# A change to a kernel

A Trainium2 kernel in raw Bass. Each change is traced through the code before it is run; then its result is given, and at the end why.

## The inputs

From the reference program:

~~~python
D_MODEL = 1024
BATCH = 1
SEQ = 1024
DEPTH = 1
DEC_BATCH = 8
DEC_SEQ = 8
PAST_LEN = 8192
PAGE_SIZE = 128
MIX_WIDTH = D_MODEL
WIDTH_A = MIX_WIDTH // 2
WIDTH_B = MIX_WIDTH - WIDTH_A
CHUNK = 128
HEADS_A = 8
HEAD_DIM_A = WIDTH_A // HEADS_A
POOL_WINDOWS = (2, 4, 8, 16)
POOL_GROUPS = len(POOL_WINDOWS)
POOL_GROUP_DIM = WIDTH_B // POOL_GROUPS
POOL_HIST = max(POOL_WINDOWS) - 1
PROJ_WIDTH = 2 * WIDTH_A + WIDTH_B
N_MEM = 256
X_HEADS = 4
X_HEAD_DIM = D_MODEL // X_HEADS
N_EXPERT_GROUPS = 4
EXPERTS_PER_GROUP = 4
N_EXPERTS = N_EXPERT_GROUPS * EXPERTS_PER_GROUP
TOP_K_INNER = 2
D_EXPERT = D_MODEL // 4
EPS = 1e-6
kernel_name = "hymba_gmlp_pool_hmoe_step"
~~~

The reference program's inputs, by name, type and shape:

~~~text
x_prompt: float32 [1, 1024, 1024]
x_sample: float32 [8, 8, 1024]
cache_mem_k: float32 [1, 8, 256, 4, 256]
cache_mem_v: float32 [1, 8, 256, 4, 256]
state_pool: float32 [1, 8, 15, 512]
mem_prompt: float32 [1, 256, 1024]
g_mix: float32 [1, 1024]
w_in: float32 [1, 1024, 1536]
g_v: float32 [1, 512]
w_s: float32 [1, 8, 128, 128]
b_s: float32 [1, 8, 128]
w_pool: float32 [1, 4, 128, 128]
s_pool: float32 [1, 512]
w_out: float32 [1, 1024, 1024]
g_mem: float32 [1024]
g_xattn: float32 [1, 1024]
w_xq: float32 [1, 1024, 1024]
w_xk: float32 [1, 1024, 1024]
w_xv: float32 [1, 1024, 1024]
w_xo: float32 [1, 1024, 1024]
g_ffn: float32 [1, 1024]
w_group: float32 [1, 1024, 4]
b_group: float32 [1, 4]
w_router: float32 [1, 1024, 16]
b_router: float32 [1, 16]
w_gate: float32 [1, 16, 1024, 256]
w_up: float32 [1, 16, 1024, 256]
w_down: float32 [1, 16, 256, 1024]
g_final: float32 [1024]
~~~

## The kernel

This version passes the check below. Parts that the changes do not touch are left out, as marked.

~~~python
from contextlib import ExitStack
import numpy as np
import concourse.bass as bass
from concourse import mybir
F32 = mybir.dt.float32
I32 = mybir.dt.int32
BF16 = mybir.dt.bfloat16
F32R = mybir.dt.float32r
ALU = mybir.AluOpType
ACT = mybir.ActivationFunctionType
AX_X = mybir.AxisListType.X
ds = bass.ds
P = 128
# ... lines 14 to 29 left out
EG, EE = 4, 4
NE = EG * EE
# ... lines 32 to 35 left out
NTILE = (PAIRS + NE * (P - 1)) // P
MIN_TILES = -(-PAIRS // P)
ESZ = KC * 2 * FE + FC * D
NL2 = EG + NE
# ... lines 40 to 76 left out
def bcast(ap, n):
    return ap.rearrange("p (a o) -> p a o", o=1).to_broadcast([ap.shape[0], ap.shape[1], n])
def memory_block(nc, io, keep):
    with ExitStack() as ctx:
        sem = Sems(nc, keep["all"], "m")
        sb = lambda n, s, d=F32: ctx.enter_context(nc.sbuf_tensor("m_" + n, s, d))
# ... lines 83 to 114 left out
        def _(pool):
# ... lines 116 to 118 left out
            pool.affine_select(out=ident[:, :], in_=ident[:, :], compare_op=ALU.not_equal, fill=1.0, base=0,
                               pattern=[[-1, P]], channel_multiplier=1).then_inc(id_ok, 1)
            for m in range(MC):
                pool.wait_ge(sq_ok, m + 1)
                pool.tensor_scalar(st[:, 4 * m + 1:4 * m + 2], st[:, 4 * m:4 * m + 1], 1.0 / D, EPS, ALU.mult,
                                   ALU.add).then_inc(r_ok, 1)
# ... lines 125 to 144 left out
        def _(dve):
# ... lines 146 to 149 left out
            for m in range(MC):
                dve.wait_ge(tr_ok, m + 1)
                dve.tensor_tensor(hT[:, m, :, :], ps[:, 0:2, :].rearrange("p b (c t) -> p (b c) t", t=P),
                                  bcast(keep["gcol"][:, 0:KC], P), ALU.mult).then_inc(hT_ok, 1)
# ... lines 154 to 192 left out
    sb = lambda n, s: keep.update({n: ctx.enter_context(nc.sbuf_tensor("a_" + n, s, F32))})
# ... lines 194 to 215 left out
def mixing_block(nc, io, keep, x1_dram):
    with ExitStack() as ctx:
        sem = Sems(nc, keep["all"], "a")
        sb = lambda n, s, d=F32: ctx.enter_context(nc.sbuf_tensor("a_" + n, s, d))
# ... lines 220 to 270 left out
        def _(pool):
            pool.wait_ge(mix_ld, 16 * keep["mix_loads"])
            pool.affine_select(out=wsT[:, :, :], in_=wsT[:, :, :], compare_op=ALU.is_ge, fill=0.0, base=0,
                               pattern=[[0, HA], [1, P]], channel_multiplier=-1).then_inc(mask_ok, 1)
            pool.affine_select(out=wsTs[:, :, :], in_=wsTs[:, :, :], compare_op=ALU.is_ge, fill=0.0, base=0,
                               pattern=[[0, HA], [1, ROWS_S]], channel_multiplier=-1).then_inc(mask_ok, 1)
            def x_rms(t, like):
                c = 4 * (like % 2)
                pool.wait_ge(sq_ok, t + 1)
                pool.tensor_scalar(st[:, c + 1:c + 2], st[:, c:c + 1], 1.0 / D, EPS, ALU.mult, ALU.add).then_inc(mean_ok, 1)
# ... lines 281 to 286 left out
            def step(s, like):
                if like + 2 < NT:
                    x_rms(s + 2, like + 2)
                if like < NT:
                    pool.wait_ge(vsq_ok, s + 1)
                    pool.tensor_scalar(st[:, 9:10], st[:, 8:9], 1.0 / WA, EPS, ALU.mult, ALU.add).then_inc(vmean_ok, 1)
# ... lines 293 to 349 left out
        def _(dve):
# ... lines 351 to 356 left out
            def read_hT(t, like):
# ... lines 358 to 360 left out
                dve.tensor_tensor(hT[like % 2][:, :, :], ps[:, 0:2, :].rearrange("p b (c t) -> p (b c) t", t=P),
                                  bcast(gmix, P), ALU.mult).then_inc(hT_ok, 1)
# ... lines 363 to 365 left out
            def step(s, like):
# ... lines 367 to 376 left out
                if like >= 1:
# ... lines 378 to 380 left out
                    dve.tensor_tensor(catT[:, KC // 2:KC, :], ps[:, 6, :].rearrange("p (c t) -> p c t", t=P),
                                      bcast(spool, P), ALU.mult).then_inc(y_ok, 1)
# ... lines 383 to 394 left out
                if like >= 1:
# ... lines 396 to 400 left out
                    for h in range(2):
                        dve.wait_ge(out_ps, 2 * s - 1 + h)
                        half = xr[:, (like - 1) % 2, h * 512:(h + 1) * 512]
                        dve.tensor_tensor(half, half, ps[:, 7 if h == 0 else 5, :], ALU.add).then_inc(x1_ok, 1)
# ... lines 405 to 533 left out
def attention_block(nc, io, keep, x1_dram, y_dram):
    plan = attention_plan()
    PAIR = 2 * P
    SCALE = float(XD) ** -0.5
    with ExitStack() as ctx:
        sem = Sems(nc, keep["all"], "t")
        sb = lambda n, s, d=F32: ctx.enter_context(nc.sbuf_tensor("t_" + n, s, d))
# ... lines 541 to 597 left out
        def _(pool):
            pool.memset(qSm[:, :, :, :], 0.0).then_inc(zero_ok, 1)
            for n in range(NT):
                pool.wait_ge(sq_ok, n + 1)
                pool.tensor_scalar(st[:, 4 * n + 1:4 * n + 2], st[:, 4 * n:4 * n + 1], 1.0 / D, EPS, ALU.mult,
                                   ALU.add).then_inc(r_ok, 1)
# ... lines 604 to 662 left out
        def _(dve):
# ... lines 664 to 668 left out
            def softmax(k, scores, out, groups, wait, ok):
                dve.wait_ge(*wait)
                c, rows = 4 * (k % 4), out.shape[0]
                dve.tensor_reduce(sm[0:rows, 0, c:c + groups], scores, AX_X, ALU.max).then_inc(max_ok, 1)
# ... lines 673 to 677 left out
                return dve.tensor_tensor(out, out, bcast(sm[0:rows, 0, c:c + groups], NM), ALU.mult).then_inc(ok, 1)
            scale(0)
            for op, n, rot in plan:
                kind = op[0]
                bank = None if rot is None else ps[:, 2 + rot % 2, :]
                if kind == "th":
# ... lines 684 to 690 left out
                    dve.tensor_tensor(hT[:, :, j * P:(j + 1) * P], ps[:, 0:2, :].rearrange("p b (c t) -> p (b c) t", t=P),
                                      bcast(gx, P), ALU.mult).then_inc(t_ok, 1)
# ... lines 693 to 708 left out
                elif kind == "out":
# ... lines 710 to 712 left out
                    dve.tensor_tensor(x, x, bank, ALU.add).then_inc(rot_ok[rot % 2], 1)
                elif kind == "outs":
                    dve.wait_ge(done["outs"], n)
                    x = X[0:ROWS_S, TS, op[1] * 512:(op[1] + 1) * 512]
                    dve.tensor_tensor(x, x, bank[0:ROWS_S, :], ALU.add).then_inc(rot_ok[rot % 2], 1)
# ... lines 718 to 792 left out
                    pe.wait_ge(kv_ld[i % NRING], 16 * (i // NRING + 1))
                    if i == 0:
                        read_out(pe, lambda o: o[0] == "qst")
                    if i < NB:
                        kc = ring[:, i % NRING, :].rearrange("p (c m) -> p c m", c=KC)
                        for h in range(XH):
                            for dc in range(DC):
                                last = pe.matmul(ps[0:ROWS_S, 6 + h // 2, h % 2 * NM:(h % 2 + 1) * NM],
                                                 qSm[:, 2 * h + dc, i, :], kc[:, 2 * h + dc, :],
                                                 start=(i == 0 and h % 2 + dc == 0),
                                                 stop=(i == NB - 1 and h % 2 + dc == DC))
                    else:
                        b = i - NB
                        if b == 0:
                            read_out(pe, lambda o: o[0] == "tps")
                        vc = ring[:, i % NRING, :].rearrange("p (m n) -> p m n", m=MC)
                        for c in range(KC):
                            for mc in range(MC):
                                last = pe.matmul(bank[:, c * NL:(c + 1) * NL], vc[:, mc, c * P:(c + 1) * P],
                                                 pS[:, c // DC * MC + mc, b * NL:(b + 1) * NL], start=(mc == 0), stop=(mc == MC - 1))
                elif kind == "tps":
                    pe.wait_ge(ES_ok, 1)
                    for c in range(KC):
                        last = pe.transpose(bank[:, c * ROWS_S:(c + 1) * ROWS_S], ES[:, c * P:(c + 1) * P],
                                            ident[0:ROWS_S, 0:ROWS_S])
                elif kind == "outs":
                    if op[1] == 0:
                        read_out(pe, lambda o: o[0] == "kv" and o[1] >= NB)
                    for c in range(KC):
                        last = pe.matmul(bank[0:ROWS_S, :], oS[:, c, :], w_o[:, c, op[1] * 512:(op[1] + 1) * 512],
                                         start=(c == 0), stop=(c == KC - 1))
                last.then_inc(done[kind], 1)
def routing_buffers(nc, top, keep):
    def sb(name, shape):
        nonlocal top
        top -= -(-int(np.prod(shape[1:])) * 4 // 64) * 64
        keep[name] = nc.alloc_sbuf_tensor_at("r_" + name, shape, F32, offset=top)
    sb("gffn", [P, D])
    sb("wr", [P, KC, NL2])
    sb("brow", [1, NL2])
    sb("before", [P, P])
    sb("cst", [P, 4 + NT + NTILE + P])
    sb("tok", [P, 2, NT])
    keep["rc_ld"] = Sems(nc, keep["all"], "r")("c_ld")
def load_routing_buffers(sp, io, keep):
    consts = [(keep["gffn"][:, :], io["g_ffn"].to_broadcast([P, D])), (keep["wr"][:, :, :], io["w_r"]),
              (keep["brow"][:, :], io["b_r"]), (keep["before"][:, :], io["before"]),
              (keep["cst"][:, :], io["cst"].to_broadcast([P, 4 + NT + NTILE + P])), (keep["tok"][:, :, :], io["tok"])]
    for dst, src in consts:
        sp.dma_start(dst, src).then_inc(keep["rc_ld"], 16)
    keep["routing_loads"] = len(consts)
def routing_block(nc, io, keep, h_dram):
    with ExitStack() as ctx:
        sem = Sems(nc, keep["all"], "r")
        sb = lambda n, s, d=F32: ctx.enter_context(nc.sbuf_tensor("r_" + n, s, d))
        X, ps, ident, nhalf = keep["x"], keep["ps"], keep["ident"], keep["nhalf"]
        POS, WT, IDX, TAB = (keep[n] for n in ("pos", "wt", "idx", "tab"))
        K2 = 2 * NT
        NTHR = NT
        AHEAD, XB = 3, 3
        BT = lambda n: slice(6, 8) if n % 2 else slice(0, 2)
        gffn, wr, brow, before, cst, tok, c_ld = (keep[n] for n in ("gffn", "wr", "brow", "before", "cst", "tok", "rc_ld"))
        ones = sb("ones", [P, P])
        xs = sb("xs", [P, XB, D])
        hT = [sb(f"hT{i}", [P, KC, P]) for i in range(2)]
        junk = sb("junk", [P, D], BF16)
        st = sb("st", [P, 4 * NT])
        GL, EL = sb("GL", [P, NT, EG]), sb("EL", [P, NT, EG, EE])
        t4a, t4b, G1, d4, sel, sel2 = (sb(n, [P, NT, 4]) for n in ("t4a", "t4b", "G1", "d4", "sel", "sel2"))
        H = sb("H", [P, 2, NT, EE])
        m = {n: sb(n, [P, NT]) for n in ("gmax", "gsum", "gp", "km", "m1", "m2", "dm", "ex", "den", "rden")}
        prod = sb("prod", [P, NT, EG, EE])
        M = sb("M", [P, 2, NT, NE])
        Ms = sb("Ms", [P, NT, NE])
        tot = sb("tot", [P, NT, NE])
        run = sb("run", [P, NT + 1, NE])
        rank = sb("rank", [P, NT, NE])
        big = sb("big", [P, K2, P])
        cmp9 = sb("cmp9", [P, NE, NTHR])
        tl, ea, eb, base = (sb(n, [P, NE]) for n in ("tl", "ea", "eb", "base"))
        rk, bk, fl, rr, tt, pf = (sb(n, [P, K2]) for n in ("rk", "bk", "fl", "rr", "tt", "pf"))
        cmp8 = sb("cmp8", [P, K2, NTHR - 1])
        A = sb("A", [P, K2, NTILE])
        te = sb("te", [P, NTILE, NE])
        tef = sb("tef", [P, NTILE])
        first, started, used = sb("first", [P, NTILE]), sb("started", [P, NTILE]), sb("used", [P, NE])
        tt32 = sb("tt32", [P, NTILE, NTILE])
        ones_ok, h_st = sem("ones_ok"), sem("h_st", XB)
        sq_ok, r_ok, xs_ok, tr_ps, hT_ok, lg_ps, lg_ok = (
            sem(n) for n in ("sq_ok", "r_ok", "xs_ok", "tr_ps", "hT_ok", "lg_ps", "lg_ok"))
        step_ok, gd_ok, ge_ok, dm_ok, ex_ok, M_ok, cnt_ps, AB_ok, idx_ps = (
            sem(n) for n in ("step_ok", "gd_ok", "ge_ok", "dm_ok", "ex_ok", "M_ok", "cnt_ps", "AB_ok", "idx_ps"))
        tab_ok, lgT_ok, lgt_ps = sem("tab_ok"), sem("lgT_ok"), sem("lgt_ps")
        lgT = sb("lgT", [NL2, NT, P])
        tl0, row0 = sb("tl0", [P, 1]), sb("row0", [P, 1], I32)
        fall4 = cst[:, 0:4]
        thr = cst[:, 4:4 + NTHR]
        itile = cst[:, 4 + NTHR:4 + NTHR + NTILE]
        irow = cst[:, 4 + NTHR + NTILE:]
        block = ctx.enter_context(nc.Block())
        @block.sync
        def _(sp):
            for n in range(NT):
                sp.wait_ge(xs_ok, n + 1)
                sp.dma_start(h_dram[n * P:(n + 1) * P, :], xs[:, n % XB, :]).then_inc(h_st[n % XB], 16)
            for b in range(XB):
                sp.wait_ge(h_st[b], 16 * len(range(b, NT, XB)))
            sp.wait_ge(tab_ok, 1)
            row = sp.value_load(row0[0:1, 0:1], min_val=0, max_val=(NE - 1) * P)
            for p in range(3):
                sp.dma_start(keep["raw"][:, p, :], io["w_e"][ds(row, P), p * FC * D:(p + 1) * FC * D]).then_inc(
                    keep["w_ld"][p], 16)
        @block.gpsimd
        def _(pool):
            pool.memset(ones[:, :], 1.0).then_inc(ones_ok, 1)
            for n in range(NT):
                pool.wait_ge(sq_ok, n + 1)
                pool.tensor_scalar(st[:, 4 * n + 1:4 * n + 2], st[:, 4 * n:4 * n + 1], 1.0 / D, EPS, ALU.mult,
                                   ALU.add).then_inc(r_ok, 1)
                pool.wait_ge(r_ok, 2 * n + 1)
                pool.tensor_tensor(st[:, 4 * n + 2:4 * n + 3], st[:, 4 * n + 1:4 * n + 2], nhalf[:, :],
                                   ALU.pow).then_inc(r_ok, 1)
        @block.scalar
        def _(act):
            def square(n):
                if n:
                    act.wait_ge(sq_ok, n)
                act.activation(junk[:, :], X[:, n, :], ACT.Square, accum_out=st[:, 4 * n:4 * n + 1]).then_inc(sq_ok, 1)
            def copy_logits(n):
                act.wait_ge(lg_ps, n + 1)
                act.copy(lgT[:, n, :], ps[0:NL2, 2 + n % 3, 0:P]).then_inc(lgT_ok, 1)
            for n in range(AHEAD):
                square(n)
            for n in range(NT):
                if n + AHEAD < NT:
                    square(n + AHEAD)
                act.wait_ge(tr_ps, n + 1)
                if n >= 2:
                    act.wait_ge(lg_ps, n - 1)
                act.copy(hT[n % 2][:, :, :], ps[:, BT(n), :].rearrange("p b (c t) -> p (b c) t", t=P)).then_inc(hT_ok, 1)
                if n >= 2:
                    copy_logits(n - 2)
            copy_logits(NT - 2)
            copy_logits(NT - 1)
            act.wait_ge(gd_ok, 1)
            act.activation(t4b[:, :, :], d4[:, :, :], ACT.Exp).then_inc(ge_ok, 1)
            act.wait_ge(dm_ok, 1)
            act.activation(m["ex"][:, :], m["dm"][:, :], ACT.Exp).then_inc(ex_ok, 1)
        @block.tensor
        def _(pe):
            def logits(n):
                pe.wait_ge(hT_ok, n + 1)
                if n >= 3:
                    pe.wait_ge(lgT_ok, n - 2)
                out = ps[0:NL2, 2 + n % 3, 0:P]
                for c in range(KC):
                    pe.matmul(out, wr[:, c, :], hT[n % 2][:, c, :], start=(c == 0), stop=False)
                pe.matmul(out, brow[:, :], ones[0:1, :], start=False, stop=True).then_inc(lg_ps, 1)
            def turn_logits(n):
                pe.wait_ge(lgT_ok, n + 1)
                pe.transpose(ps[:, 5, n * NL2:(n + 1) * NL2], lgT[:, n, :], ident[0:NL2, 0:NL2]).then_inc(lgt_ps, 1)
            pe.wait_ge(c_ld, 16 * keep["routing_loads"])
            pe.wait_ge(ones_ok, 1)
            for n in range(NT):
                pe.wait_ge(xs_ok, n + 1)
                if n >= 2:
                    pe.wait_ge(hT_ok, n - 1)
# ... lines 960 to 972 left out
            pe.matmul(ps[:, 3, 0:NT * NE], before[:, :], Mf, start=True, stop=True)
            pe.matmul(ps[:, 4, 0:NT * NE], ones[:, :], Mf, start=True, stop=True).then_inc(cnt_ps, 1)
# ... lines 975 to 979 left out
        def _(dve):
# ... lines 981 to 989 left out
            def then(ins):
                count[0] += 1
                ins.then_inc(step_ok, 1)
                dve.wait_ge(step_ok, count[0])
            v, r = dve.tensor_tensor, dve.tensor_reduce
            dve.wait_ge(lgt_ps, NT)
            lg = ps[:, 5, 0:NT * NL2].rearrange("p (t n) -> p t n", n=NL2)
            dve.tensor_copy(EL[:, :, :, :].rearrange("p t g e -> p t (g e)"), lg[:, :, EG:NL2])
            then(dve.tensor_copy(GL[:, :, :], lg[:, :, 0:EG]))
            then(r(m["gmax"][:, :], GL[:, :, :], AX_X, ALU.max))
            v(d4[:, :, :], GL[:, :, :], bcast(m["gmax"][:, :], 4), ALU.subtract).then_inc(gd_ok, 1)
            f4 = fall4.rearrange("p (o n) -> p o n", o=1).to_broadcast([P, NT, 4])
            def first_of(out, x, top):
                then(v(t4a[:, :, :], x, bcast(top, 4), ALU.is_equal))
                then(v(t4a[:, :, :], t4a[:, :, :], f4, ALU.mult))
                then(r(m["km"][:, :], t4a[:, :, :], AX_X, ALU.max))
                then(v(out, t4a[:, :, :], bcast(m["km"][:, :], 4), ALU.is_equal))
            first_of(G1[:, :, :], GL[:, :, :], m["gmax"][:, :])
            dve.wait_ge(ge_ok, 1)
            then(r(m["gsum"][:, :], t4b[:, :, :], AX_X, ALU.add))
            then(dve.reciprocal(m["gp"][:, :], m["gsum"][:, :]))
            g1e = G1[:, :, :].rearrange("p t (g o) -> p t g o", o=1).to_broadcast([P, NT, EG, EE])
            then(v(prod[:, :, :, :], EL[:, :, :, :], g1e, ALU.mult))
            then(r(sel[:, :, :], prod[:, :, :, :].rearrange("p t g e -> p t e g"), AX_X, ALU.add))
            then(r(m["m1"][:, :], sel[:, :, :], AX_X, ALU.max))
            first_of(H[:, 0, :, :], sel[:, :, :], m["m1"][:, :])
            then(dve.scalar_tensor_tensor(out=sel2[:, :, :], in0=H[:, 0, :, :], scalar=-3.0e38, in1=sel[:, :, :],
                                          op0=ALU.mult, op1=ALU.add))
            then(r(m["m2"][:, :], sel2[:, :, :], AX_X, ALU.max))
            first_of(H[:, 1, :, :], sel2[:, :, :], m["m2"][:, :])
            v(m["dm"][:, :], m["m2"][:, :], m["m1"][:, :], ALU.subtract).then_inc(dm_ok, 1)
            dve.wait_ge(ex_ok, 1)
            then(dve.tensor_scalar(m["den"][:, :], m["ex"][:, :], 1.0, None, ALU.add))
            then(dve.reciprocal(m["rden"][:, :], m["den"][:, :]))
            then(v(WT[:, 0, :], m["gp"][:, :], m["rden"][:, :], ALU.mult))
            then(v(WT[:, 1, :], WT[:, 0, :], m["ex"][:, :], ALU.mult))
            then(v(G1[:, :, :], G1[:, :, :], bcast(tok[:, 1, :], 4), ALU.mult))
            for k in range(2):
                for g in range(EG):
                    last = v(M[:, k, :, g * EE:(g + 1) * EE], H[:, k, :, :],
                             G1[:, :, g:g + 1].to_broadcast([P, NT, EE]), ALU.mult)
            then(last)
            v(Ms[:, :, :], M[:, 0, :, :], M[:, 1, :, :], ALU.add).then_inc(M_ok, 1)
            dve.wait_ge(cnt_ps, 1)
            dve.memset(run[:, 0, :], 0.0)
            then(dve.tensor_copy(tot[:, :, :], ps[:, 4, 0:NT * NE].rearrange("p (t e) -> p t e", e=NE)))
            for t in range(NT):
                then(v(run[:, t + 1, :], run[:, t, :], tot[:, t, :], ALU.add))
            then(v(rank[:, :, :], run[:, 0:NT, :], ps[:, 3, 0:NT * NE].rearrange("p (t e) -> p t e", e=NE), ALU.add))
            then(v(cmp9[:, :, :], bcast(run[:, NT, :], NTHR), thr.rearrange("p (o n) -> p o n", o=1).to_broadcast(
                [P, NE, NTHR]), ALU.is_gt))
            then(r(tl[:, :], cmp9[:, :, :], AX_X, ALU.add))
            then(dve.tensor_copy(ea[:, :], tl[:, :]))
            src, dst = ea, eb
            for k in (1, 2, 4, 8):
                dve.tensor_copy(dst[:, 0:k], src[:, 0:k])
                then(v(dst[:, k:NE], src[:, k:NE], src[:, 0:NE - k], ALU.add))
                src, dst = dst, src
            end = src
            then(v(base[:, :], end[:, :], tl[:, :], ALU.subtract))
            then(dve.tensor_scalar(used[:, :], end[:, :], 0.0, None, ALU.is_equal))
            then(r(tl0[:, :], used[:, :], AX_X, ALU.add))
            then(dve.tensor_scalar(row0[:, :], tl0[:, :], float(P), None, ALU.mult))
            dve.sem_inc(tab_ok, 1)
            for k in range(2):
                then(v(prod[:, :, :, :].rearrange("p t g e -> p t (g e)"), M[:, k, :, :], rank[:, :, :], ALU.mult))
                then(r(rk[:, k * NT:(k + 1) * NT], prod[:, :, :, :].rearrange("p t g e -> p t (g e)"), AX_X, ALU.add))
                then(v(prod[:, :, :, :].rearrange("p t g e -> p t (g e)"), M[:, k, :, :],
                       base[:, :].rearrange("p (o e) -> p o e", o=1).to_broadcast([P, NT, NE]), ALU.mult))
                then(r(bk[:, k * NT:(k + 1) * NT], prod[:, :, :, :].rearrange("p t g e -> p t (g e)"), AX_X, ALU.add))
            then(v(cmp8[:, :, :], bcast(rk[:, :], NTHR - 1), thr[:, 1:NTHR].rearrange("p (o n) -> p o n", o=1).to_broadcast(
                [P, K2, NTHR - 1]), ALU.is_ge))
            then(r(fl[:, :], cmp8[:, :, :], AX_X, ALU.add))
            dve.scalar_tensor_tensor(out=rr[:, :], in0=fl[:, :], scalar=-float(P), in1=rk[:, :], op0=ALU.mult, op1=ALU.add)
            then(v(tt[:, :], bk[:, :], fl[:, :], ALU.add))
            then(dve.scalar_tensor_tensor(out=pf[:, :], in0=tt[:, :], scalar=float(P), in1=rr[:, :], op0=ALU.mult,
                                          op1=ALU.add))
            then(dve.tensor_copy(POS[:, :], pf[:, :]))
            v(big[:, :, :], bcast(rr[:, :], P), irow.rearrange("p (o n) -> p o n", o=1).to_broadcast([P, K2, P]),
              ALU.is_equal)
            then(v(A[:, :, :], bcast(tt[:, :], NTILE), itile.rearrange("p (o n) -> p o n", o=1).to_broadcast(
                [P, K2, NTILE]), ALU.is_equal))
            for k in range(2):
                last = v(A[:, k * NT:(k + 1) * NT, :], A[:, k * NT:(k + 1) * NT, :], bcast(tok[:, 0, :], NTILE), ALU.mult)
            last.then_inc(AB_ok, 1)
            then(dve.tensor_scalar(used[:, :], tl[:, :], 0.0, None, ALU.is_gt))
            over = lambda x: x.rearrange("p (o e) -> p o e", o=1).to_broadcast([P, NTILE, NE])
            then(v(te[:, :, :], over(base[:, :]), bcast(itile, NE), ALU.is_equal))
            then(v(te[:, :, :], te[:, :, :], over(used[:, :]), ALU.mult))
            then(r(first[:, :], te[:, :, :], AX_X, ALU.add))
            then(v(te[:, :, :], te[:, :, :], over(itile[:, 0:NE]), ALU.mult))
            then(r(tef[:, :], te[:, :, :], AX_X, ALU.add))
            then(dve.tensor_scalar(tef[:, :], tef[:, :], float(P), None, ALU.mult))
            then(dve.tensor_copy(TAB[:, 1, :], tef[:, :]))
            then(v(te[:, :, :], over(base[:, :]), bcast(itile, NE), ALU.is_le))
            then(v(te[:, :, :], te[:, :, :], over(used[:, :]), ALU.mult))
            then(r(started[:, :], te[:, :, :], AX_X, ALU.add))
            then(v(TAB[:, 0, :], started[:, :], first[:, :], ALU.mult))
            then(dve.tensor_scalar(tef[:, :], started[:, :], -1.0, None, ALU.add))
            then(v(tt32[:, :, :], bcast(tef[:, :], NTILE), started[:, :].rearrange("p (o n) -> p o n", o=1).to_broadcast(
                [P, NTILE, NTILE]), ALU.is_gt))
            then(r(tef[:, :], tt32[:, :, :], AX_X, ALU.add))
            then(dve.tensor_scalar(TAB[:, 3, :], tef[:, :], 1.0, None, ALU.add))
            then(v(tef[:, :], end[:, NE - 1:NE].to_broadcast([P, NTILE]), itile, ALU.is_gt))
            then(v(TAB[:, 2, :], started[:, :], tef[:, :], ALU.mult))
            then(r(used[:, 0:2], tef[:, :].rearrange("p (t o) -> p o t", o=2), AX_X, ALU.add))
            then(dve.tensor_scalar(TAB[:, 4, 0:2], used[:, 0:2], 16.0, None, ALU.mult))
            dve.wait_ge(idx_ps, 1)
            dve.tensor_copy(IDX[:, :], ps[:, 5, 0:NTILE])
def split_product(pe, out, pairs):
    for n, ((xh, xl), (wh, wl)) in enumerate(pairs):
        pe.matmul(out, xh, wh, start=(n == 0), stop=False)
        pe.matmul(out, xh, wl, start=False, stop=False)
        last = pe.matmul(out, xl, wh, start=False, stop=(n == len(pairs) - 1))
    return last
def experts_block(nc, io, keep, h_dram, y_dram):
    PIECE = FC * D
    assert 2 * PIECE == KC * 2 * FE
    with ExitStack() as ctx:
        sem = Sems(nc, keep["all"], "e")
        sb = lambda n, s, d=F32: ctx.enter_context(nc.sbuf_tensor("e_" + n, s, d))
        ps, ident, IDX, TAB = (keep[n] for n in ("ps", "ident", "idx", "tab"))
        Wh, Wl = sb("Wh", [P, 2 * ESZ], F32R), sb("Wl", [P, 2 * ESZ], F32R)
        raw, w_ld = keep["raw"], keep["w_ld"]
        xg = sb("xg", [P, 2, D])
        xTh, xTl = ([sb(f"xT{n}{i}", [P, KC, P], F32R) for i in range(2)] for n in "hl")
        aTh, aTl = ([sb(f"aT{n}{i}", [P, FC, P], F32R) for i in range(2)] for n in "hl")
        sg, a = sb("sg", [P, FE]), sb("a", [P, FE])
        y = sb("y", [P, 2, D])
        x_ld, y_st = sem("x_ld", 2), sem("y_st", 2)
        hi_ok, lo_ok = sem("hi_ok", 3), sem("lo_ok", 3)
        tr_ps, xTh_ok, xT_ok, gu_ps, sg_ok, a_ok, aT_ps, aTh_ok, aT_ok, dn_ps, y_ok = (
            sem(n) for n in ("tr_ps", "xTh_ok", "xT_ok", "gu_ps", "sg_ok", "a_ok", "aT_ps", "aTh_ok", "aT_ok", "dn_ps",
                             "y_ok"))
        block = ctx.enter_context(nc.Block())
        def starts(eng, j):
            return eng.value_load(TAB[0:1, 0, ds(j, 1)], min_val=0, max_val=NE)
        def started(eng, j):
            return eng.value_load(TAB[0:1, 2, ds(j, 1)], min_val=0, max_val=NE)
        def buffer(n):
            return (n + 1) % 2 * ESZ
        def tile_steps(eng, emit):
            def unless_empty(s, like):
                with eng.If(started(eng, s - 1) >= 1):
                    emit(s, like)
            for s in range(4):
                emit(s, s)
            for lo, hi, each in ((4, MIN_TILES - 1, emit), (MIN_TILES - 1, NTILE - 2, unless_empty)):
                with eng.Fori(0, (hi - lo) // 2) as i:
                    for u in range(2):
                        each(2 * i + (lo + u), 4 + u)
            for s in range(NTILE - 2, NTILE + 1):
                unless_empty(s, s)
        @block.sync
        def _(sp):
            with sp.Fori(1, NTILE) as j:
                n = starts(sp, j)
                with sp.If(n >= 1):
                    row = sp.value_load(TAB[0:1, 1, ds(j, 1)], min_val=0, max_val=(NE - 1) * P)
                    for p, at in ((0, 0), (1, PIECE), (2, 2 * PIECE)):
                        sp.wait_ge(lo_ok[p], n)
                        sp.dma_start(raw[:, p, :], io["w_e"][ds(row, P), at:at + PIECE]).then_inc(w_ld[p], 16)
        @block.gpsimd
        def _(pool):
            def fetch(j):
                if j >= 2:
                    pool.wait_ge(tr_ps, j - 1)
                pool.indirect_dma_start(xg[:, j % 2, :], None, h_dram[:, :],
                                        bass.IndirectOffsetOnAxis(ap=IDX[:, j:j + 1], axis=0)).then_inc(x_ld[j % 2], 16)
            for j in range(NTILE):
                if j < MIN_TILES + 2:
                    fetch(j)
                else:
                    with pool.If(started(pool, j - 2) >= 1):
                        fetch(j)
        @block.scalar
        def _(act):
            def round_piece(j, p):
                n = starts(act, j)
                with act.If(n >= 1):
                    free = act.value_load(TAB[0:1, 3, ds(j, 1)], min_val=1, max_val=NTILE + 1)
                    off = buffer(n)
                    for q in p:
                        act.wait_ge(w_ld[q], 16 * n)
                        if q == 2:
                            act.wait_ge(dn_ps, 2 * free)
                        else:
                            act.wait_ge(gu_ps, free)
                        act.copy(Wh[:, ds(off + q * PIECE, PIECE)], raw[:, q, :]).then_inc(hi_ok[q], 1)
            def round_xT(j, like):
                act.wait_ge(tr_ps, j + 1)
                if like >= 2:
                    act.wait_ge(gu_ps, j)
                act.copy(xTh[like % 2][:, :, :], ps[:, 0:2, :].rearrange("p b (c t) -> p (b c) t", t=P)).then_inc(
                    xTh_ok, 1)
            round_piece(0, (0, 1))
            round_xT(0, 0)
            round_piece(0, (2,))
            round_piece(1, (0, 1))
            def step(s, like):
                if like + 1 < NTILE:
                    round_xT(s + 1, like + 1)
                if like < NTILE:
                    act.wait_ge(gu_ps, s + 2)
                    if like >= 1:
                        act.wait_ge(a_ok, s)
                    act.activation(sg[:, :], ps[:, 2 + like % 2, 0:FE], ACT.Silu).then_inc(sg_ok, 1)
                if like + 2 < NTILE:
                    round_piece(s + 2, (0,))
                if like < NTILE:
                    act.wait_ge(aT_ps, s + 1)
                    if like >= 2:
                        act.wait_ge(dn_ps, 2 * (s - 1) + 2)
                    act.copy(aTh[like % 2][:, :, :], ps[:, 6, 0:FC * P].rearrange("p (c t) -> p c t", t=P)).then_inc(
                        aTh_ok, 1)
                if like + 2 < NTILE:
                    round_piece(s + 2, (1,))
                if like >= 1:
                    par = (like - 1) % 2
                    act.wait_ge(dn_ps, 2 * (s - 1) + 3)
                    if like >= 3:
                        act.wait_ge(y_st[par], 8 * (s - 1 - par))
                    act.copy(y[:, par, 0:512], ps[:, 4, :]).then_inc(y_ok, 1)
                    act.wait_ge(dn_ps, 2 * (s - 1) + 4)
                    act.copy(y[:, par, 512:D], ps[:, 5, :]).then_inc(y_ok, 1)
                if like + 1 < NTILE:
                    round_piece(s + 1, (2,))
                if like >= 1:
                    act.wait_ge(y_ok, 2 * (s - 1) + 2)
                    act.dma_start(y_dram[ds((s - 1) * P, P), :], y[:, par, :]).then_inc(y_st[par], 16)
            tile_steps(act, step)
            stores = [act.value_load(TAB[0:1, 4, par:par + 1], min_val=16, max_val=8 * NTILE) for par in range(2)]
            for par in range(2):
                act.wait_ge(y_st[par], stores[par])
            act.copy(sg[0:1, 0:1], ident[0:1, 0:1])
        @block.vector
        def _(dve):
            def rest_of_piece(j, p):
                n = starts(dve, j)
                with dve.If(n >= 1):
                    off = buffer(n)
                    for q in p:
                        dve.wait_ge(hi_ok[q], n)
                        at = ds(off + q * PIECE, PIECE)
                        dve.tensor_tensor(Wl[:, at], raw[:, q, :], Wh[:, at].bitcast(F32), ALU.subtract).then_inc(
                            lo_ok[q], 1)
            def rest_of_xT(j, like):
                dve.wait_ge(xTh_ok, j + 1)
                dve.tensor_tensor(xTl[like % 2][:, :, :], ps[:, 0:2, :].rearrange("p b (c t) -> p (b c) t", t=P),
                                  xTh[like % 2][:, :, :].bitcast(F32), ALU.subtract).then_inc(xT_ok, 1)
            for q in range(3):
                dve.sem_inc(lo_ok[q], 1)
            rest_of_piece(0, (0, 1))
            rest_of_xT(0, 0)
            rest_of_piece(0, (2,))
            rest_of_piece(1, (0, 1))
            def step(s, like):
                if like + 1 < NTILE:
                    rest_of_xT(s + 1, like + 1)
                if like < NTILE:
                    dve.wait_ge(sg_ok, s + 1)
                    if like >= 1:
                        dve.wait_ge(aT_ps, s)
                    dve.tensor_tensor(a[:, :], sg[:, :], ps[:, 2 + like % 2, FE:2 * FE], ALU.mult).then_inc(a_ok, 1)
                if like + 2 < NTILE:
                    rest_of_piece(s + 2, (0,))
                if like < NTILE:
                    dve.wait_ge(aTh_ok, s + 1)
                    dve.tensor_tensor(aTl[like % 2][:, :, :], ps[:, 6, 0:FC * P].rearrange("p (c t) -> p c t", t=P),
                                      aTh[like % 2][:, :, :].bitcast(F32), ALU.subtract).then_inc(aT_ok, 1)
                if like + 2 < NTILE:
                    rest_of_piece(s + 2, (1,))
                if like + 1 < NTILE:
                    rest_of_piece(s + 1, (2,))
            tile_steps(dve, step)
        @block.tensor
        def _(pe):
            def turn(j, like):
                pe.wait_ge(x_ld[like % 2], 8 * (j - like % 2) + 16)
                if like >= 1:
                    pe.wait_ge(xT_ok, j)
                for c in range(KC):
                    last = pe.transpose(ps[:, c // 4, c % 4 * P:(c % 4 + 1) * P], xg[:, like % 2, c * P:(c + 1) * P],
                                        ident[:, :])
                last.then_inc(tr_ps, 1)
            def weights(off, at):
                return Wh[:, ds(off + at, 512)], Wl[:, ds(off + at, 512)]
            def gate_up(j, like, n):
                pe.wait_ge(xT_ok, j + 1)
                if like >= 2:
                    pe.wait_ge(a_ok, j - 1)
                pe.wait_ge(lo_ok[0], n + 1)
                pe.wait_ge(lo_ok[1], n + 1)
                off = buffer(n)
                split_product(pe, ps[:, 2 + like % 2, :],
                              [((xTh[like % 2][:, c, :], xTl[like % 2][:, c, :]), weights(off, c * 2 * FE))
                               for c in range(KC)]).then_inc(gu_ps, 1)
            def turn_a(j, like):
                pe.wait_ge(a_ok, j + 1)
                if like >= 1:
                    pe.wait_ge(aT_ok, j)
                for c in range(FC):
                    last = pe.transpose(ps[:, 6, c * P:(c + 1) * P], a[:, c * P:(c + 1) * P], ident[:, :])
                last.then_inc(aT_ps, 1)
            def down(j, like, n):
                pe.wait_ge(aT_ok, j + 1)
                pe.wait_ge(lo_ok[2], n + 1)
                off = buffer(n)
                for h in range(2):
                    if like >= 1:
                        pe.wait_ge(y_ok, 2 * j - 1 + h)
                    split_product(pe, ps[:, 4 + h, :],
                                  [((aTh[like % 2][:, c, :], aTl[like % 2][:, c, :]),
                                    weights(off, KC * 2 * FE + c * D + h * 512)) for c in range(FC)]).then_inc(dn_ps, 1)
            pe.sem_inc(gu_ps, 1)
            pe.sem_inc(dn_ps, 2)
            turn(0, 0)
            def step(s, like, last, this):
                if like + 1 < NTILE:
                    turn(s + 1, like + 1)
                if like < NTILE:
                    gate_up(s, like, this)
                if like >= 1:
                    down(s - 1, like - 1, last)
                if like < NTILE:
                    turn_a(s, like)
            this = None
            for s in range(4):
                last, this = this, started(pe, s)
                step(s, s, last, this)
            for lo, hi in ((4, MIN_TILES - 1), (MIN_TILES - 1, NTILE - 2)):
                with pe.Fori(0, (hi - lo) // 2) as i:
                    s = 2 * i + lo
                    n = [started(pe, s - 1), started(pe, s)]
                    with ExitStack() as maybe:
                        if lo > 4:
                            maybe.enter_context(pe.If(n[0] >= 1))
                        step(s, 4, n[0], n[1])
                        if lo > 4:
                            maybe.enter_context(pe.If(n[1] >= 1))
                        step(s + 1, 5, n[1], started(pe, s + 1))
            for s in range(NTILE - 2, NTILE + 1):
                last = started(pe, s - 1)
                with pe.If(last >= 1):
                    step(s, s, last, started(pe, s) if s < NTILE else None)
def combine_block(nc, io, keep, y_dram):
    with ExitStack() as ctx:
        sem = Sems(nc, keep["all"], "c")
        sb = lambda n, s, d=F32: ctx.enter_context(nc.sbuf_tensor("c_" + n, s, d))
        X, POS, WT, nhalf = (keep[n] for n in ("x", "pos", "wt", "nhalf"))
        NBF = 3
        gf = sb("gf", [P, D])
        o = sb("o", [P, NBF, D])
        yg = sb("yg", [P, NBF, 2, D])
        junk = sb("junk", [P, D], BF16)
        st = sb("st", [P, 4 * NT])
        g_ld, y_ld, o_st = sem("g_ld"), sem("y_ld", NBF), sem("o_st", NBF)
# ... lines 1347 to 1360 left out
        def _(pool):
# ... lines 1362 to 1370 left out
            for n in range(NT):
# ... lines 1372 to 1374 left out
                pool.tensor_scalar(st[:, 4 * n + 1:4 * n + 2], st[:, 4 * n:4 * n + 1], 1.0 / D, EPS, ALU.mult,
                                   ALU.add).then_inc(r_ok, 1)
# ... lines 1377 to 1387 left out
        def _(dve):
            def add(t):
                for k in range(2):
# ... lines 1391 to 1393 left out
                    dve.scalar_tensor_tensor(out=X[:, t, :], in0=yg[:, t % NBF, k, :], scalar=WT[:, k, t:t + 1],
                                             in1=X[:, t, :], op0=ALU.mult, op1=ALU.add).then_inc(x_ok if k else x0_ok, 1)
            add(0)
            dve.wait_ge(g_ld, 16)
            for t in range(NT):
                if t + 1 < NT:
                    add(t + 1)
# ... lines 1401 to 1410 left out
        sb = lambda c, n, s, d=F32: c.enter_context(nc.sbuf_tensor(n, s, d))
# ... lines 1412 to 1441 left out
def kernel(**inputs):
# ... lines 1443 to 1494 left out
    gu = np.concatenate([np_in["w_gate"][0], np_in["w_up"][0]], axis=2).reshape(NE, KC, P, 2 * FE).transpose(0, 2, 1, 3)
    dn = np_in["w_down"][0].reshape(NE, FC, P, D).transpose(0, 2, 1, 3)
    give("w_e", np.concatenate([gu.reshape(NE * P, -1), dn.reshape(NE * P, -1)], axis=1))
# ... lines 1498 to 1508 left out
~~~

## The check

Each version is built for the chip and then run in the instruction-level simulator with its race detector on. The run must end, and the outputs must be finite and agree with the reference within bounds. A version can fail by a data race, a semaphore race, a deadlock, NaN or inf, wrong values, a read of memory that it has not written, or a refusal by the build. The simulator fills memory that was never written with NaN and refuses most reads of bytes that still belong to an earlier tile.

## Change 1, to the kernel above

~~~diff
--- before.py
+++ after.py
@@ -1212,8 +1212,8 @@
                     act.copy(y[:, par, 0:512], ps[:, 4, :]).then_inc(y_ok, 1)
                     act.wait_ge(dn_ps, 2 * (s - 1) + 4)
                     act.copy(y[:, par, 512:D], ps[:, 5, :]).then_inc(y_ok, 1)
-                if like + 1 < NTILE:
-                    round_piece(s + 1, (2,))
+                if 1 <= like < NTILE:
+                    round_piece(s, (2,))
                 if like >= 1:
                     act.wait_ge(y_ok, 2 * (s - 1) + 2)
                     act.dma_start(y_dram[ds((s - 1) * P, P), :], y[:, par, :]).then_inc(y_st[par], 16)
@@ -1259,8 +1259,8 @@
                                       aTh[like % 2][:, :, :].bitcast(F32), ALU.subtract).then_inc(aT_ok, 1)
                 if like + 2 < NTILE:
                     rest_of_piece(s + 2, (1,))
-                if like + 1 < NTILE:
-                    rest_of_piece(s + 1, (2,))
+                if 1 <= like < NTILE:
+                    rest_of_piece(s, (2,))
             tile_steps(dve, step)
         @block.tensor
         def _(pe):
~~~

### Trace

1. The diff, in order.
   - Hunk 1, ACT `step`: `round_piece(s + 1, (2,))` under `like + 1 < NTILE` becomes `round_piece(s, (2,))` under `1 <= like < NTILE`. It touches `raw[:, 2, :]`, the third piece of `Wh`, `w_ld[2]`, `dn_ps`, `hi_ok[2]` and `TAB` rows 0 and 3.
   - Hunk 2, DVE `step`: `rest_of_piece(s + 1, (2,))` becomes `rest_of_piece(s, (2,))` under the same guard. It touches `raw[:, 2, :]`, `Wh`, `Wl`, `hi_ok[2]`, `lo_ok[2]` and `TAB` row 0.

2. Coverage of tiles. Before, tile 0 came from the prologue and tile j from step j-1. Now tile 0 still comes from the prologue, and tiles 1 to NTILE-1 come from their own step. In the Fori loops `like` is 4 or 5, so the guard holds. At s = NTILE it is false. Under `unless_empty`, step s runs if tile s-1 is non-empty, which covers every non-empty tile s. No piece is lost or doubled.

3. Does `down` still get its weights in time? `down(s)` is in PE step s+1 and waits `lo_ok[2]` >= n+1. ACT reaches the end of step s after waiting `gu_ps` s+2, `aT_ps` s+1 and `dn_ps` 2s+2. PE meets those with `gate_up(s)`, `turn_a(s)` and `down(s-1)`, all in PE step s. Neither ACT step s nor DVE step s needs `down(s)`, so PE closes no cycle here.

4. Is the third piece overwritten while in use? `act.wait_ge(dn_ps, 2 * free)` stays. `TAB[3]` is one plus the number of tiles whose start count is below n-1, so every `down` using the buffer of expert n-2 is counted. Those tiles lie at or before j-2, and their `down` calls precede this point. DVE writes `Wl` only after `hi_ok[2]` >= n. This place is ordered.

5. The `raw` pieces are single buffers, so the loader deserves a trace. SP runs, for each starting tile, `for p, at in ((0, 0), (1, PIECE), (2, 2 * PIECE))` with `sp.wait_ge(lo_ok[p], n)`, strictly in that order. Thus piece 0 of expert n is not requested until SP has passed `lo_ok[2]` >= n-1 for expert n-1. Since `lo_ok[2]` begins at 1, that means piece 2 of expert n-2 has been finished by DVE.

6. Who waits for piece 0 of expert n? ACT in step s calls `round_piece(s + 2, (0,))`, which waits `w_ld[0]` >= 16n. That call stands before the moved `round_piece(s, (2,))`. Can ACT wait there for its own later instruction?

7. First trips, with tiles 0, 1, 2, 3 starting experts 1, 2, 3, 4. The prologue finishes expert 1 wholly and pieces 0 and 1 of expert 2, leaving `lo_ok` = 3, 3, 2. SP loads all of expert 2, then pieces 0 and 1 of expert 3, and stops at `lo_ok[2]` >= 3. ACT step 0 rounds pieces 0 and 1 of expert 3, which are available; the guard skips piece 2.

8. Step 1: ACT reaches `round_piece(3, (0,))` and waits `w_ld[0]` >= 64. It stands at 48, because SP is held at `lo_ok[2]` >= 3. That value needs `rest_of_piece(1, (2,))`, now at the end of DVE step 1, which needs `hi_ok[2]` >= 2 from `round_piece(1, (2,))`, later on ACT's own queue. The Trainium skill states that the ScalarE and VectorE queues are strict FIFO, so ACT cannot go round its wait. SP waits for DVE, DVE for ACT, and ACT for SP: a cycle. In the old order, expert 2's piece 2 was done at the end of step 0.

9. A middle trip, generally: expert n-2 starts at tile j. If experts n-2 and n-1 take one tile each, expert n starts at j+2 and ACT step j blocks the same way, for any j >= 1. If either takes two tiles, the request comes in step j+1 or later, after piece 2 is done, and nothing blocks. So the hang depends on routing.

10. How likely is that pattern? The lines defining `PAIRS` are left out. From the inputs, 1024 + 64 tokens with two experts each give 2176 pairs over 16 experts, a mean of 136 against 128 per tile. This is consistent with `MIN_TILES` = 17 and `NTILE` = 32. A mean that close to 128 leaves a good share of experts on a single tile. Groups chosen less often than average put several such experts next to each other. Only one adjacent pair after the first expert, with another expert following, is needed. The router's data is not printed, so this stays probable rather than certain.

11. Weighing: the moved accesses are ordered against races, and the values would be the same if the run ended. The fault is the three-way wait among SP, ACT and DVE through the single `raw` buffer, met when two successive experts fill one tile each. The forecast is a hang.

Verdict before the run: it deadlocks (chance of passing: 9 in 100).

### Result

The version deadlocked.

~~~text
DeadlockException: Deadlock detected!
simulate(): machine quiescent with 5 timeline(s) still parked — deadlock:
  Core 0: DVE waits for ACT, ACT waits for SP, SP waits for DVE.
  The program has branches, so an instruction said to be still to come may never run.
  Core 0: DVE is stuck at I-9004 (FusedRegOps, just before kernel.py:1234): e_hi_ok0 (Sem220) is 10 and must be >= 11. ACT I-5110 (TensorCopy, kernel.py:1178) would add 1, but comes 2 instructions after I-5109, where ACT is stuck; 1 more instruction would add to it.
  Core 0: ACT is stuck at I-5109 (EventSemaphore, just before kernel.py:1178): w_ld0 (Sem190) is 160 and must be >= 176. SP I-3741 (DMACopy, kernel.py:1151) adds 16 on each pass of its loop, and SP is stuck in that loop at I-8813.
  Core 0: SP is stuck at I-8813 (FusedRegOps, just before kernel.py:1151): e_lo_ok2 (Sem225) is 9 and must be >= 10. DVE I-6411 (TensorTensor, kernel.py:1234) would add 1, but comes 19 instructions after I-9004, where DVE is stuck; 3 more instructions would add to it.
  Core 0: PE is stuck at I-8040 (EventSemaphore, just before kernel.py:1101): e_aT_ok (Sem234) is 16 and must be >= 17. DVE I-6365 (TensorTensor, kernel.py:1258) would add 1, but comes 3 instructions after I-9004, where DVE is stuck; 3 more instructions would add to it.
  Core 0: PL is stuck at I-3881 (RegisterMove, just before kernel.py:1157): e_tr_ps (Sem226) is 19 and must be >= 20. PE I-7749 (Matmult, kernel.py:1272) adds 1 on each pass of its loop, and PE is stuck in that loop at I-8040; 2 more instructions would add to it.
~~~

## Trying a fix

Step 9 found this cycle. `w_ld0` 160 below 176 is expert 11's piece 0; `e_lo_ok2` 9 below 10 lacks expert 9's piece 2, placed later by both moved calls; `e_hi_ok0` 10 follows. A repair must put piece 2 of tile s before piece 0 of s+2 on ACT and DVE.

~~~diff
--- before.py
+++ after.py
@@ -1195,4 +1195,6 @@
                         act.wait_ge(a_ok, s)
                     act.activation(sg[:, :], ps[:, 2 + like % 2, 0:FE], ACT.Silu).then_inc(sg_ok, 1)
+                if 1 <= like < NTILE:
+                    round_piece(s, (2,))
                 if like + 2 < NTILE:
                     round_piece(s + 2, (0,))
@@ -1213,6 +1215,4 @@
                     act.wait_ge(dn_ps, 2 * (s - 1) + 4)
                     act.copy(y[:, par, 512:D], ps[:, 5, :]).then_inc(y_ok, 1)
-                if 1 <= like < NTILE:
-                    round_piece(s, (2,))
                 if like >= 1:
                     act.wait_ge(y_ok, 2 * (s - 1) + 2)
@@ -1252,4 +1252,6 @@
                         dve.wait_ge(aT_ps, s)
                     dve.tensor_tensor(a[:, :], sg[:, :], ps[:, 2 + like % 2, FE:2 * FE], ALU.mult).then_inc(a_ok, 1)
+                if 1 <= like < NTILE:
+                    rest_of_piece(s, (2,))
                 if like + 2 < NTILE:
                     rest_of_piece(s + 2, (0,))
@@ -1260,6 +1262,4 @@
                 if like + 2 < NTILE:
                     rest_of_piece(s + 2, (1,))
-                if 1 <= like < NTILE:
-                    rest_of_piece(s, (2,))
             tile_steps(dve, step)
         @block.tensor
~~~

Piece 2 of tile s needs only pieces finished in earlier steps, and its `dn_ps` count needs at most `down(s-2)`, issued before the `gate_up(s)` that ACT has already awaited. DVE then raises `lo_ok[2]`, so SP can load piece 0 for tile s+2. `a_ok` and `sg_ok` precede the moved calls, so no new cycle appears. Counts, guards and space are unchanged. The remaining risk is an ordering hidden behind the hang. Chance of passing: 94 in 100.

The patched version passed the check.

The run confirms that the reordered calls end the hang and bring no race or wrong value in this routing; it was not on a chip. The patch cures the fault and keeps piece 2 in its own step, but gives up its place at the step's end, so it now precedes the `aTh` and `y` copies. "A repair must put" is too strong: reordering SP's piece loads could also break the wait.

## Why change 1 failed

The rule is in-order issue plus a single `raw` buffer per piece, which SP fills in the fixed order 0, 1, 2: it comes from the code, and from the Trainium skill's strict FIFO for ScalarE and VectorE. Before the change, each tile's piece 2 was finished on both queues at the end of the preceding step, ahead of any request for the expert two starts later. A chip would hang too: the semaphore cycle is in the program.

The trace in hindsight. The cause was the right one; steps 5 to 8 decided it and step 9 gave the general condition. Step 8's 48 against 64 holds for its assumed routing.

The message shows DVE parked at `hi_ok[0]`, in the `rest_of_piece(s + 2, (0,))` that stands ahead of the `hi_ok[2]` dependency given in step 8.

Step 10 rested on the left-out `PAIRS` and on a guess about routing. The result settles that doubt: two successive experts with one tile each do occur, at tiles 16 and 17, after the first eight experts took 16 tiles. The patched version keeps piece 2 in its own step, which shows that its place within the step was the fault.

To carry over. When a step that frees a shared load buffer is moved later on an in-order queue, check whether an earlier wait on that queue needs a load which the loader issues only after that buffer is freed. Run it with the shortest data-dependent spacing, here two successive experts of one tile each.
